# A change to a kernel

A Trainium2 kernel in Tile for eight cores. Each change is traced through the code before it is run; then its result is given, and at the end why.

## The inputs

From the reference program:

~~~python
D_MODEL = 1024
BATCH = 1
SEQ = 1024
DEPTH = 2
N_A = max(1, DEPTH // 2)
N_B = DEPTH - N_A
D_RNN = 1280
RNN_BLOCKS = 10
RNN_BW = D_RNN // RNN_BLOCKS
CONV_WIDTH = 4
LRU_C = 8.0
N_HEADS = 8
QK_NOPE = 128
QK_ROPE = 64
V_DIM = 128
KV_RANK = 256
Q_RANK = 384
ROPE_THETA = 10000.0
Q_BLOCK = 128
ATTN_SCALE = (QK_NOPE + QK_ROPE) ** -0.5
EPS = 1e-6
kernel_name = "yoco_rglru_mla_hybrid"
_drawn_inputs = setup_float32
def setup_float32(seed: int = 0) -> dict:
    key = jax.random.key(0)
    ks = jax.random.split(key, 24)
    f32 = jnp.float32
    nrm = lambda k, shape, fan_in: jax.random.normal(k, shape, f32) * (fan_in ** -0.5)
    gain = lambda k, shape: 1.0 + 0.02 * jax.random.normal(k, shape, f32)
    small = lambda k, shape: 0.01 * jax.random.normal(k, shape, f32)
    u = jax.random.uniform(ks[8], (N_A, D_RNN), f32, 0.9, 0.999)
    a0 = u ** (1.0 / LRU_C)
    lam = jnp.log(a0) - jnp.log1p(-a0)
    return {
        "x": jax.random.normal(ks[0], (BATCH, SEQ, D_MODEL), f32),
        "norm_a": gain(ks[1], (N_A, D_MODEL)),
        "w_in_a": nrm(ks[2], (N_A, D_MODEL, 2 * D_RNN), D_MODEL),
        "conv_w": nrm(ks[3], (N_A, CONV_WIDTH, D_RNN), CONV_WIDTH),
        "conv_b": small(ks[4], (N_A, D_RNN)),
        "w_rg": nrm(ks[5], (N_A, RNN_BLOCKS, RNN_BW, RNN_BW), RNN_BW),
        "b_rg": small(ks[6], (N_A, D_RNN)),
        "w_ig": nrm(ks[7], (N_A, RNN_BLOCKS, RNN_BW, RNN_BW), RNN_BW),
        "b_ig": small(ks[9], (N_A, D_RNN)),
        "lru_lambda": lam,
        "w_out_a": nrm(ks[10], (N_A, D_RNN, D_MODEL), D_RNN),
        "norm_kv": gain(ks[11], (D_MODEL,)),
        "w_dkv": nrm(ks[12], (D_MODEL, KV_RANK + QK_ROPE), D_MODEL),
        "kv_norm": gain(ks[13], (KV_RANK,)),
        "w_uk": nrm(ks[14], (KV_RANK, N_HEADS, QK_NOPE), KV_RANK),
        "w_uv": nrm(ks[15], (KV_RANK, N_HEADS, V_DIM), KV_RANK),
        "norm_b": gain(ks[16], (N_B, D_MODEL)),
        "w_in_b": nrm(ks[17], (N_B, D_MODEL, Q_RANK + N_HEADS * V_DIM), D_MODEL),
        "q_norm": gain(ks[18], (N_B, Q_RANK)),
        "w_uq": nrm(ks[19], (N_B, Q_RANK, N_HEADS, QK_NOPE + QK_ROPE), Q_RANK),
        "w_out_b": nrm(ks[20], (N_B, N_HEADS * V_DIM, D_MODEL), N_HEADS * V_DIM),
        "final_norm": gain(ks[21], (D_MODEL,)),
    }
def setup_float32(seed=0):
    import zlib
    import numpy as np
    out = dict(_drawn_inputs(seed))
    spreads = {}
    factors = {'norm_a': 5.453,
     'b_rg': 8.0,
     'b_ig': 8.0,
     'norm_kv': 8.0,
     'kv_norm': 8.0,
     'norm_b': 8.0,
     'q_norm': 8.0,
     'final_norm': 2.748}
    for name, (base, spread) in spreads.items():
        noise = np.random.default_rng([zlib.crc32(name.encode()), seed]).standard_normal(out[name].shape)
        drawn = base * np.exp(spread * noise) if base else spread * noise
        out[name] = __import__('jax').numpy.asarray(drawn.astype(out[name].dtype))
    for name, factor in factors.items():
        out[name] = (out[name] * factor).astype(out[name].dtype)
    return out
def setup_inputs():
    return {k: jnp.asarray(v).astype(jnp.bfloat16) for k, v in setup_float32(0).items()}
~~~

## The kernel

This version passes the check below.

~~~python
import numpy as np
from concourse import mybir, bass
import concourse.tile as tile
from concourse import replica_groups as rg
ACT = mybir.ActivationFunctionType
OP = mybir.AluOpType
AX = mybir.AxisListType
BF = mybir.dt.bfloat16
F32 = mybir.dt.float32
F16 = mybir.dt.float16
G8 = [list(range(8))]
ALL = ("core_a", "core_b", "hbm")
S = 1024
D = 1024
R = 1280
EPS = 1e-6
SCALE = (128 + 64) ** -0.5
MSC = 64.0
def input_shard_spec():
    return {
        "w_uk": (None, ALL, None),
        "w_uv": (None, ALL, None),
        "w_uq": (None, None, ALL, None),
        "w_rg": (None, "hbm", None, None),
        "w_ig": (None, "hbm", None, None),
        "b_rg": (None, "hbm"),
        "b_ig": (None, "hbm"),
        "lru_lambda": (None, "hbm"),
        "conv_b": (None, "hbm"),
        "conv_w": (None, None, "hbm"),
        "w_out_a": (None, "hbm", None),
    }
def _tables():
    pos = np.arange(S, dtype=np.float32)
    inv = (10000.0 ** (-np.arange(0, 64, 2, dtype=np.float32) / 64)).astype(np.float32)
    ang = (pos[:, None] * inv[None, :]).astype(np.float32)
    cos, sin = np.cos(ang).astype(np.float32), np.sin(ang).astype(np.float32)
    cos2 = np.concatenate([cos, cos], 1)
    sin2 = np.concatenate([-sin, sin], 1)
    percore = np.zeros((8, 128, 64 + 64 + 8 + 1), np.float32)
    for r in range(8):
        c, g = r // 2, r % 2
        percore[r, :, 0:64] = cos2[128 * r:128 * r + 128]
        percore[r, :, 64:128] = sin2[128 * r:128 * r + 128]
        if c:
            percore[r, :, 128 + 4 * g + c - 1] = 1.0
            percore[r, :, 136] = 1.0
    qtab = np.concatenate([cos2.T, sin2.T], 0).astype(np.float32)
    return percore, np.ascontiguousarray(qtab)
def _peer(arm, rank):
    base = arm.logical - arm.logical % 8
    phys = rg.logical_to_physical_core_id(base + rank, 0)
    ca = rg.CoreAddress.from_physical(phys)
    return ca.pnc, ca.rid, rg.get_dma_mask_from_physical(arm.pa.phys, phys)
def _engines(mask):
    return bin(mask).count("1")
def kernel(tc, ins, outs):
    nc = tc.nc
    percore, qtab = _tables()
    pc_d = nc.inline_tensor(percore, name="percore_tab")
    qt_d = nc.inline_tensor(qtab.astype(np.float16), name="qrope_tab")
    id_d = nc.inline_tensor(np.eye(128, dtype=np.float16), name="ident_tab")
    V, A, P, T, SY = nc.vector, nc.scalar, nc.gpsimd, nc.tensor, nc.sync
    E = mybir.EngineType
    with tc.sbuf_pool(name="sb", bufs=1) as sb:
        la_cm = tc.sbuf_pool(name="la", bufs=1)
        la = la_cm.__enter__()
        pa_cm = tc.psum_pool(name="pa", bufs=8)
        pp = pa_cm.__enter__()
        def bank(name, shape=(128, 512), dt=F32):
            return pp.tile(list(shape), dt, name=name, tag="bank")
        pid = SY.partition_id()
        vpid = V.partition_id()
        ppid = P.partition_id()
        pown0 = (ppid % 2) * 128
        own0 = (vpid % 2) * 128
        oth0 = 128 - own0
        xo = la.tile([128, 2, D], BF, name="xo")
        for a in range(2):
            SY.dma_start(out=xo[:, a, :], in_=ins["x"][0, bass.ds((pid // 2) * 256 + 128 * a, 128), :])
        xh = la.tile([3, D], BF, name="xh")
        SY.dma_start(out=xh[:], in_=ins["x"][0, bass.ds((((pid // 2) + 3) % 4) * 256 + 253, 3), :])
        pct = sb.tile([128, 137], F32, name="pct")
        SY.dma_start(out=pct[:], in_=pc_d[bass.ds(pid, 1), :, :].rearrange("a p f -> (a p) f"))
        lamr = la.tile([5, 128], BF, name="lamr")
        A.dma_start(out=lamr[:], in_=ins["lru_lambda"][0].rearrange("(t p) -> t p", p=128))
        ident = sb.tile([128, 128], F16, name="ident")
        A.dma_start(out=ident[:], in_=id_d[:, :])
        ones = la.tile([128, 512], BF, name="ones")
        V.memset(ones[:], 1.0)
        par = la.tile([64, 128], BF, name="par")
        V.memset(par[:], 0.0)
        par2 = la.tile([32, 128], BF, name="par2")
        V.memset(par2[:], 0.0)
        rows = {}
        def load_rows(tile_, base, lst):
            off = 0
            for eng, nm, cnt, ap in lst:
                eng.dma_start(out=tile_[off:off + cnt, :], in_=ap)
                rows[nm] = (base + off, base + off + cnt)
                off += cnt
        load_rows(par, 0, (
            (A, "na", 8, ins["norm_a"][0].rearrange("(t p) -> t p", p=128)),
            (P, "cw", 20, ins["conv_w"][0].rearrange("j (t p) -> (j t) p", p=128)),
            (A, "brg", 5, ins["b_rg"][0].rearrange("(t p) -> t p", p=128)),
            (P, "big", 5, ins["b_ig"][0].rearrange("(t p) -> t p", p=128)),
            (P, "cb", 5, ins["conv_b"][0].rearrange("(t p) -> t p", p=128)),
        ))
        load_rows(par2, 64, (
            (P, "nkv", 8, ins["norm_kv"][:].rearrange("(t p) -> t p", p=128)),
            (P, "nb", 8, ins["norm_b"][0].rearrange("(t p) -> t p", p=128)),
            (P, "kvn", 2, ins["kv_norm"][:].rearrange("(t p) -> t p", p=128)),
            (P, "qn", 3, ins["q_norm"][0].rearrange("(t p) -> t p", p=128)),
        ))
        win = la.tile([128, 8, 1280], BF, name="win")
        gcol = (pid % 2) * 640
        def load_win(c0, c1, d0):
            SY.dma_start(out=win[:, :, c0:c1],
                         in_=ins["w_in_a"][0, :, bass.ds(gcol + d0, c1 - c0)].rearrange("(k p) n -> p k n", p=128))
        wrg = la.tile([128, 5, 128], BF, name="wrg")
        wig = la.tile([128, 5, 128], BF, name="wig")
        load_win(0, 256, 0)
        load_win(256, 640, 256)
        SY.dma_start(out=wrg[:], in_=ins["w_rg"][0].rearrange("n c d -> c n d"))
        SY.dma_start(out=wig[:], in_=ins["w_ig"][0].rearrange("n c d -> c n d"))
        load_win(640, 1280, 1280)
        woa = sb.tile([128, 5, D], BF, name="woa")
        SY.dma_start(out=woa[:], in_=ins["w_out_a"][0].rearrange("(k p) n -> p k n", p=128))
        wdkv = la.tile([128, 8, 320], BF, name="wdkv")
        SY.dma_start(out=wdkv[:], in_=ins["w_dkv"][:, :].rearrange("(k p) n -> p k n", p=128))
        wib = sb.tile([128, 8, 1408], BF, name="wib")
        SY.dma_start(out=wib[:, :, 0:384], in_=ins["w_in_b"][0, :, 0:384].rearrange("(k p) n -> p k n", p=128))
        wuk = sb.tile([128, 2, 128], BF, name="wuk")
        SY.dma_start(out=wuk[:], in_=ins["w_uk"][:, 0, :].rearrange("(k p) n -> p k n", p=128))
        wuv = sb.tile([128, 2, 128], BF, name="wuv")
        SY.dma_start(out=wuv[:], in_=ins["w_uv"][:, 0, :].rearrange("(k p) n -> p k n", p=128))
        wuq = sb.tile([128, 3, 256], BF, name="wuq")
        uq = ins["w_uq"][0, :, 0, :].rearrange("(k p) n -> p k n", p=128)
        SY.dma_start(out=wuq[:, :, 0:192], in_=uq)
        SY.dma_start(out=wuq[:, :, 192:224], in_=uq[:, :, 160:192])
        SY.dma_start(out=wuq[:, :, 224:256], in_=uq[:, :, 128:160])
        SY.dma_start(out=wib[:, :, 384:896], in_=ins["w_in_b"][0, :, 384:896].rearrange("(k p) n -> p k n", p=128))
        identb = sb.tile([128, 128], BF, name="identb")
        mhalf = sb.tile([128, 2], F32, name="mhalf")
        V.memset(mhalf[:], -0.5)
        def powm(out, ms, eps=EPS):
            n, p = out.shape[1], out.shape[0]
            if eps:
                P.tensor_scalar(ms, ms, eps, None, op0=OP.add)
            P.tensor_tensor(out, ms, mhalf[0:p, 0:n], op=OP.pow)
        ms_cm = tc.manual_schedule(engines={E.Activation, E.PE, E.DVE, E.Pool, E.SP})
        ms_cm.__enter__()
        sq = sb.tile([128, D], F32, name="sq")
        sqv = la.tile([128, D], BF, name="sqv")
        ms = [la.tile([128, 1], F32, name=f"ms{a}") for a in range(2)]
        msh = la.tile([3, 1], F32, name="msh")
        sqh = la.tile([3, D], F32, name="sqh")
        V.tensor_copy(identb[:], ident[:])
        def spin(n, w=512):
            pw0 = bank("pw0")
            for k in range(n):
                T.matmul(pw0[:, 0:w], lhsT=ones[:, 0:128], rhs=ones[:, 0:w], start=True, stop=True)
        spin(5)
        plam = bank("plam", (128, 8), BF)
        T.transpose(plam[:, 0:5], lamr[:], identb[0:5, 0:5])
        lam = la.tile([128, 5], F32, name="lam")
        V.tensor_copy(lam[:], plam[:, 0:5])
        sp0 = la.tile([128, 5], F32, name="sp0")
        sp1 = la.tile([128, 5], F32, name="sp1")
        nsp = la.tile([128, 5], F32, name="nsp")
        A.activation(sp0[:], lam[:], ACT.Abs)
        A.activation(sp0[:], sp0[:], ACT.Exp, scale=-1.0)
        A.activation(sp0[:], sp0[:], ACT.Ln, bias=1.0)
        V.tensor_scalar(sp1[:], lam[:], -1.0, 0.0, op0=OP.mult, op1=OP.max)
        V.scalar_tensor_tensor(sqv[:], xo[:, 0, :], 1.0 / 1024.0, xo[:, 0, :], op0=OP.mult, op1=OP.mult, accum_out=ms[0][:])
        A.activation(sqh[:], xh[:], ACT.Square, scale=1.0 / 32.0, accum_out=msh[:])
        warm = la.tile([128, 1], F32, name="warm")
        A.activation(warm[:], mhalf[:, 0:1], ACT.Tanh)
        rstd = la.tile([128, 2], F32, name="rstd")
        rstdh = la.tile([3, 1], F32, name="rstdh")
        V.scalar_tensor_tensor(sqv[:], xo[:, 1, :], 1.0 / 1024.0, xo[:, 1, :], op0=OP.mult, op1=OP.mult, accum_out=ms[1][:])
        powm(rstd[:, 0:1], ms[0][:])
        V.tensor_scalar(ms[1][:], ms[1][:], EPS, None, op0=OP.add)
        powm(rstd[:, 1:2], ms[1][:], 0.0)
        powm(rstdh[:], msh[:])
        prm = sb.tile([128, 96], F32, name="prm")
        def prms(nm):
            a, b = rows[nm]
            return prm[:, a:b]
        spin(5)
        ppar = bank("ppar", (128, 64), BF)
        T.transpose(ppar[:], par[:], identb[0:64, 0:64])
        spin(2)
        xn = la.tile([128, 2, D], F16, name="xn")
        V.tensor_scalar(xn[:, 0, :], xo[:, 0, :], rstd[:, 0:1], None, op0=OP.mult)
        V.tensor_copy(prm[:, 0:64], ppar[:])
        V.tensor_tensor(nsp[:], sp0[:], sp1[:], op=OP.add)
        V.tensor_scalar(xn[:, 1, :], xo[:, 1, :], rstd[:, 1:2], None, op0=OP.mult)
        V.tensor_scalar(nsp[:], nsp[:], 2.0, None, op0=OP.mult)
        hb2 = la.tile([128, 10], F32, name="hb2")
        V.tensor_scalar(hb2[:], prm[:, rows["brg"][0]:rows["big"][1]], 0.5, None, op0=OP.mult)
        V.tensor_tensor(rstdh[:], rstdh[:], pct[0:3, 136:137], op=OP.mult)
        xhn = la.tile([3, D], F16, name="xhn")
        V.tensor_scalar(xhn[:], xh[:], rstdh[:], None, op0=OP.mult)
        cw = prms("cw")
        NT, TW = 5, 256
        diag = la.tile([128, 5, 4, 128], BF, name="diag")
        for t in (0, 2, 4):
            for j in range(4):
                P.tensor_scalar(diag[:, t, j, :], identb[:], cw[:, j * 5 + t:j * 5 + t + 1], None, op0=OP.mult)
        hT = la.tile([128, 8, 259], F16, name="hT")
        pts = [bank("pt", (128, 4, 256), F16) for _ in range(2)]
        for a in range(2):
            for k in range(8):
                T.transpose(pts[k // 4][:, k % 4, 128 * a:128 * a + 128], xn[:, a, 128 * k:128 * k + 128], ident[:])
        pth = bank("pth", (128, 8, 4), F16)
        spin(2, 256)
        for k in range(8):
            T.transpose(pth[:, k, 0:3], xhn[:, 128 * k:128 * k + 128], ident[0:3, 0:3])
        spin(4, 256)
        na = prms("na").unsqueeze(2)
        for h in range(2):
            V.tensor_tensor(hT[:, 2 * h:2 * h + 2, 3:259], pts[0][:, 2 * h:2 * h + 2, :], na[:, 2 * h:2 * h + 2].to_broadcast([128, 2, 256]), op=OP.mult)
        for k in range(4, 8):
            A.activation(hT[:, k, 3:259], pts[1][:, k - 4, :], ACT.Copy, scale=prms("na")[:, k:k + 1])
        V.tensor_tensor(hT[:, :, 0:3], pth[:, :, 0:3], na.to_broadcast([128, 8, 3]), op=OP.mult)
        xb = la.tile([128, NT, 259], F16, name="xb")
        xc = la.tile([128, NT, TW], F16, name="xc")
        thr = la.tile([128, NT, TW], F32, name="thr")
        thi = la.tile([128, NT, TW], F16, name="thi")
        L = la.tile([128, NT, TW], F32, name="L")
        av = la.tile([128, NT, TW], F32, name="av")
        tl = la.tile([128, NT, TW], F32, name="tl")
        sv = la.tile([128, NT, TW], F16, name="sv")
        ix = la.tile([128, NT, TW], F16, name="ix")
        qx = la.tile([128, NT, TW], F16, name="qx")
        pf = la.tile([128, NT, TW], F16, name="pf")
        bt = la.tile([128, NT, TW], F16, name="bt")
        hs = la.tile([128, NT, TW], F16, name="hs")
        sg = la.tile([128, NT, TW], F16, name="sg")
        ya = sb.tile([128, NT, 128], F16, name="ya")
        yb = sb.tile([128, NT, 128], F16, name="yb")
        yt = la.tile([128, NT, TW], F16, name="yt")
        zero = la.tile([128, TW], F16, name="zero")
        V.memset(zero[:], 0.0)
        for t in (1, 3):
            for j in range(4):
                V.tensor_scalar(diag[:, t, j, :], identb[:], cw[:, j * 5 + t:j * 5 + t + 1], None, op0=OP.mult)
        csrc = la.tile([128, 10], F32, name="csrc")
        cg = la.tile([128, 8, 10], F32, name="cg")
        def mm_xb(t):
            ps = bank("xbps")
            for k in range(8):
                T.matmul(ps[:, 0:259], lhsT=win[:, k, 128 * t:128 * t + 128], rhs=hT[:, k, :], start=(k == 0), stop=(k == 7))
            A.activation(xb[:, t, :], ps[:, 0:259], ACT.Copy)
        def mm_conv(t):
            pc = bank("pc")
            for j in range(4):
                T.matmul(pc[:, 0:TW], lhsT=diag[:, t, j, :], rhs=xb[:, t, j:j + TW], start=(j == 0), stop=(j == 3))
            V.tensor_scalar(xc[:, t, :], pc[:, 0:TW], prms("cb")[:, t:t + 1], None, op0=OP.add)
        def decay(t):
            V.scalar_tensor_tensor(qx[:, t, :], av[:, t, :], 1.0, ix[:, t, :], op0=OP.add, op1=OP.mult)
            V.tensor_tensor_scan(pf[:, t, :], av[:, t, :], zero[:], 1.0, op0=OP.mult, op1=OP.add)
        def mm_gates(t):
            pr = bank("pr")
            T.matmul(pr[:, 0:TW], lhsT=wrg[:, t, :], rhs=xc[:, t, :], start=True, stop=True)
            pi = bank("pi")
            T.matmul(pi[:, 0:TW], lhsT=wig[:, t, :], rhs=xc[:, t, :], start=True, stop=True)
            A.activation(thr[:, t, :], pr[:, 0:TW], ACT.Tanh, scale=0.5, bias=hb2[:, t:t + 1])
            A.activation(thi[:, t, :], pi[:, 0:TW], ACT.Tanh, scale=0.5, bias=hb2[:, NT + t:NT + t + 1])
            V.tensor_scalar(L[:, t, :], thr[:, t, :], 1.0, nsp[:, t:t + 1], op0=OP.add, op1=OP.mult)
            A.activation(av[:, t, :], L[:, t, :], ACT.Exp, scale=-2.0)
            A.activation(tl[:, t, :], L[:, t, :], ACT.Tanh)
            P.tensor_tensor(ix[:, t, :], thi[:, t, :], xc[:, t, :], op=OP.mult)
            P.tensor_tensor(ix[:, t, :], ix[:, t, :], xc[:, t, :], op=OP.add)
        pgs = {}
        def mm_gate(t):
            pg = bank("pg")
            for k in range(8):
                T.matmul(pg[:, 0:TW], lhsT=win[:, k, 640 + 128 * t:768 + 128 * t], rhs=hT[:, k, 3:259], start=(k == 0), stop=(k == 7))
            pgs[t] = pg
        xres = sb.tile([128, D], BF, name="xres")
        P.tensor_copy(xres[:], xo[:, bass.ds(ppid % 2, 1), :].rearrange("p a f -> p (a f)"))
        mm_xb(0)
        mm_xb(1)
        mm_conv(0)
        mm_xb(2)
        for t in range(NT):
            if t + 1 < NT:
                mm_conv(t + 1)
            mm_gates(t)
            if t:
                decay(t - 1)
            if t + 3 < NT:
                mm_xb(t + 3)
            else:
                mm_gate(t + 3 - NT)
        for t in range(3, NT):
            mm_gate(t)
        decay(NT - 1)
        ppar2 = bank("ppar2", (128, 32), BF)
        T.transpose(ppar2[:], par2[:], identb[0:32, 0:32])
        V.tensor_copy(prm[:, 64:96], ppar2[:])
        wdkvn = sb.tile([128, 8, 320], F16, name="wdkvn")
        wibn = sb.tile([128, 8, 384], F16, name="wibn")
        def fold_q(eng, ks):
            for k in ks:
                eng.tensor_scalar(wibn[:, k, :], wib[:, k, 0:384], prms("nb")[:, k:k + 1], None, op0=OP.mult)
        fold_q(P, range(0, 3))
        for t in range(NT):
            A.activation(sv[:, t, :], tl[:, t, :], ACT.Sqrt, scale=1.0 / 16.0)
        def inp(t):
            V.tensor_tensor(bt[:, t, :], sv[:, t, :], qx[:, t, :], op=OP.mult)
        inp(0)
        for t in range(NT):
            if t + 1 < NT:
                inp(t + 1)
            V.tensor_tensor_scan(hs[:, t, :], av[:, t, :], bt[:, t, :], 0.0, op0=OP.mult, op1=OP.add)
        V.tensor_copy(csrc[:, 0:5].unsqueeze(2), pf[:, :, TW - 1:TW])
        V.tensor_copy(csrc[:, 5:10].unsqueeze(2), hs[:, :, TW - 1:TW])
        with tc.collective(replica_groups=G8, shared_outs=[cg[:]], sems=1, alternate_barrier_sems=True) as cc:
            inc = cc.remote_dma_broadcast_einops(cg[:], csrc[:], remote_sem=cc.sems[0], repeat="R p f -> S p R f")
            cc.wait_inc(cc.sems[0], inc, acquire=[cg[:]])
        fence = sb.tile([1, 10], F32, name="fence")
        SY.dma_start(out=fence[:], in_=cg[0:1, 0, :])
        SY.dma_start(out=wib[:, :, 896:1408], in_=ins["w_in_b"][0, :, 896:1408].rearrange("(k p) n -> p k n", p=128))
        qt = sb.tile([128, S], F16, name="qt")
        SY.dma_start(out=qt[:], in_=qt_d[:, :])
        rx = sb.tile([128, 1], F32, name="rx")
        rx32 = sb.tile([128, 1], F32, name="rx32")
        rx2e = sb.tile([128, 1], F32, name="rx2e")
        for t in range(NT):
            tg = la.tile([128, TW], F32, name="tg", bufs=4)
            A.activation(tg[:], pgs[t][:, 0:TW], ACT.Tanh, scale=0.5)
            V.scalar_tensor_tensor(sg[:, t, :], tg[:], 1.0, pgs[t][:, 0:TW], op0=OP.add, op1=OP.mult)
        V.tensor_copy(rx[:], rstd[:, bass.ds(vpid % 2, 1)])
        V.scalar_tensor_tensor(rx2e[:], rx[:], EPS, rx[:], op0=OP.mult, op1=OP.mult)
        V.tensor_scalar(rx32[:], rx[:], 1.0 / 32.0, None, op0=OP.mult)
        for k in range(8):
            A.activation(wdkvn[:, k, :], wdkv[:, k, :], ACT.Copy, scale=prms("nkv")[:, k:k + 1])
        for k in range(3, 8):
            A.activation(wibn[:, k, :], wib[:, k, 0:384], ACT.Copy, scale=prms("nb")[:, k:k + 1])
        pw = bank("pw")
        for k in range(7):
            T.matmul(pw[:], lhsT=sg[:, 0, 0:128], rhs=woa[:, 0, 0:512], start=True, stop=True)
        poa = [bank("poa") for _ in range(2)]
        pob = [bank("pob") for _ in range(2)]
        for hh in range(2):
            T.matmul(pob[hh][:], lhsT=identb[:], rhs=xres[:, 512 * hh:512 * hh + 512], start=True, stop=False)
        ca = la.tile([128, NT, 2, 4], F32, name="ca")
        ch = la.tile([128, NT, 2, 4], F32, name="ch")
        for dst, c0 in ((ca, 0), (ch, 5)):
            for g in range(2):
                V.tensor_copy(dst[:].rearrange("p t g c -> p g t c")[:, g],
                              cg[:, :, c0:c0 + 5].rearrange("p (c g) t -> p g t c", g=2)[:, g])
        V.memset(ca[:, :, :, 0:1], 0.0)
        V.tensor_tensor_scan(ch[:].rearrange("p t g c -> p (t g c)"), ca[:].rearrange("p t g c -> p (t g c)"),
                             ch[:].rearrange("p t g c -> p (t g c)"), 0.0, op0=OP.mult, op1=OP.add)
        V.tensor_tensor(ca[:].rearrange("p t g c -> p t (g c)"), ch[:].rearrange("p t g c -> p t (g c)"),
                        pct[:, 128:136].unsqueeze(1).to_broadcast([128, NT, 8]), op=OP.mult)
        carry = la.tile([128, NT], F32, name="carry")
        V.reduce_sum(carry[:], ca[:].rearrange("p t g c -> p t (g c)"), axis=AX.X)
        def full(t):
            V.scalar_tensor_tensor(yt[:, t, :], pf[:, t, :], carry[:, t:t + 1], hs[:, t, :], op0=OP.mult, op1=OP.add)
        full(0)
        for t in range(NT):
            if t + 1 < NT:
                full(t + 1)
            V.tensor_tensor(ya[:, t, :], yt[:, t, bass.ds(oth0, 128)], sg[:, t, bass.ds(oth0, 128)], op=OP.mult)
            P.tensor_tensor(yb[:, t, :], yt[:, t, bass.ds(pown0, 128)], sg[:, t, bass.ds(pown0, 128)], op=OP.mult)
        snd = [sb.tile([128, 512], F16, name=f"snd{h}") for h in range(2)]
        rcv = [sb.tile([128, 512], F16, name=f"rcv{h}") for h in range(2)]
        for k in range(NT):
            for hh in range(2):
                T.matmul(poa[hh][:], lhsT=ya[:, k, :], rhs=woa[:, k, 512 * hh:512 * hh + 512], start=(k == 0), stop=(k == NT - 1))
        A.activation(snd[0][:], poa[0][:], ACT.Copy)
        V.tensor_copy(snd[1][:], poa[1][:])
        with tc.collective(replica_groups=G8, shared_outs=[rcv[0][:], rcv[1][:]], sems=2, alternate_barrier_sems=True) as cc:
            for arm in tc.SwitchCoreId([E.Pool], n=128):
                pnc, rid, mask = _peer(arm, (arm.logical % 8) ^ 1)
                for hh in range(2):
                    cc.remote_dma(rcv[hh][:], snd[hh][:], remote_sem=cc.sems[hh], pid=pnc, routing_id=rid, dma_engine_mask=mask)
                for hh in range(2):
                    cc.wait_inc(cc.sems[hh], _engines(mask), acquire=[rcv[hh][:]])
        x1h = sb.tile([128, D], BF, name="x1h")
        x1l = sb.tile([128, D], BF, name="x1l")
        n16 = sb.tile([128, D], F16, name="n16")
        ms2 = sb.tile([128, 2], F32, name="ms2")
        hT2 = [sb.tile([128, 4, 128], F16, name=f"hT2_{h}") for h in range(2)]
        hb = sb.tile([128, 8, 128], F16, name="hb")
        for k in range(NT):
            for hh in range(2):
                T.matmul(pob[hh][:], lhsT=yb[:, k, :], rhs=woa[:, k, 512 * hh:512 * hh + 512], start=False, stop=False)
        for hh in range(2):
            T.matmul(pob[hh][:], lhsT=ident[:], rhs=rcv[hh][:], start=False, stop=True)
        V.tensor_scalar(n16[:, 0:512], pob[0][:], rx[:], None, op0=OP.mult)
        A.activation(n16[:, 512:1024], pob[1][:], ACT.Copy, scale=rx[:])
        for hh in range(2):
            c = slice(512 * hh, 512 * hh + 512)
            pt = bank("pt2", (128, 4, 128), F16)
            for k4 in range(4):
                T.transpose(pt[:, k4, :], n16[:, 512 * hh + 128 * k4:512 * hh + 128 * k4 + 128], ident[:])
            V.tensor_copy(hT2[hh][:], pt[:])
            A.activation(sq[:, c], pob[hh][:], ACT.Square, scale=rx32[:], accum_out=ms2[:, hh:hh + 1])
        for hh in range(2):
            A.activation(x1h[:, 512 * hh:512 * hh + 512], pob[hh][:], ACT.Copy)
        msx = sb.tile([128, 1], F32, name="msx")
        V.scalar_tensor_tensor(msx[:], ms2[:, 0:1], rx2e[:], ms2[:, 1:2], op0=OP.add, op1=OP.add)
        rs1 = sb.tile([128, 1], F32, name="rs1")
        powm(rs1[:], msx[:], 0.0)
        rs1h = sb.tile([128, 1], F32, name="rs1h")
        V.tensor_scalar(rs1h[:], rs1[:], 0.5, None, op0=OP.mult)
        rtab = sb.tile([128, 128], F32, name="rtab")
        V.tensor_scalar(rtab[:], pct[:, 0:128], rs1[:], None, op0=OP.mult)
        pkv = bank("pkv")
        for k in range(8):
            T.matmul(pkv[:, 0:320], lhsT=hT2[k // 4][:, k % 4, :], rhs=wdkvn[:, k, :], start=(k == 0), stop=(k == 7))
        pq = bank("pq")
        for k in range(8):
            T.matmul(pq[:, 0:384], lhsT=hT2[k // 4][:, k % 4, :], rhs=wibn[:, k, :], start=(k == 0), stop=(k == 7))
        la_cm.__exit__(None, None, None)
        at_cm = tc.sbuf_pool(name="at", bufs=1, reuse_waits="tile")
        at = at_cm.__enter__()
        msl = at.tile([128, 2], F32, name="msl")
        rsl = at.tile([128, 2], F32, name="rsl")
        ckr = at.tile([128, 384], F16, name="ckr")
        cq = at.tile([128, 384], F16, name="cq")
        kt1 = at.tile([128, 64], F32, name="kt1")
        kt2 = at.tile([128, 64], F32, name="kt2")
        skv = at.tile([128, 3, 128], F16, name="skv")
        scq = at.tile([128, 3, 128], F16, name="scq")
        def latent(ps, n, j):
            A.activation(sq[:, 0:n], ps[:, 0:n], ACT.Square, scale=n ** -0.5, accum_out=msl[:, j:j + 1])
            V.scalar_tensor_tensor(msl[:, j:j + 1], msx[:], EPS, msl[:, j:j + 1], op0=OP.mult, op1=OP.add)
            powm(rsl[:, j:j + 1], msl[:, j:j + 1], 0.0)
        def send_t(src, dst):
            pt = bank("pt3", (128, 3, 128), F16)
            for j in range(3):
                T.transpose(pt[:, j, :], src[:, 128 * j:128 * j + 128], ident[:])
            V.tensor_copy(dst[:], pt[:])
        sgb = at.tile([128, D], F16, name="sgb")
        pgb = [bank("pgb") for _ in range(2)]
        def gate_mm(i0, i1):
            for i in range(i0, i1):
                hh, k = divmod(i, 8)
                T.matmul(pgb[hh][:], lhsT=hb[:, k, :], rhs=wib[:, k, 384 + 512 * hh:896 + 512 * hh], start=(k == 0), stop=(k == 7))
        def gate_act(hh):
            c = slice(512 * hh, 512 * hh + 512)
            tg2 = at.tile([128, 512], F32, name="tg2", bufs=2)
            A.activation(tg2[:], pgb[hh][:], ACT.Tanh, scale=rs1h[:])
            V.scalar_tensor_tensor(tg2[:], tg2[:], 1.0, pgb[hh][:], op0=OP.add, op1=OP.mult)
            P.tensor_scalar(sgb[:, c], tg2[:], rs1h[:], None, op0=OP.mult)
        gkv = at.tile([128, 3, 8, 128], F16, name="gkv")
        gq = at.tile([128, 3, 8, 128], F16, name="gq")
        with tc.collective(replica_groups=G8, shared_outs=[gkv[:], gq[:]], sems=2, alternate_barrier_sems=True) as cc:
            latent(pkv, 256, 0)
            for k in range(4):
                A.activation(hb[:, k, :], hT2[0][:, k, :], ACT.Copy, scale=prms("nb")[:, k:k + 1])
            V.tensor_tensor(kt1[:], pkv[:, 256:320], rtab[:, 0:64], op=OP.mult)
            V.tensor_tensor(kt2[:, 0:32], pkv[:, 288:320], rtab[:, 64:96], op=OP.mult)
            V.tensor_tensor(kt2[:, 32:64], pkv[:, 256:288], rtab[:, 96:128], op=OP.mult)
            V.tensor_tensor(ckr[:, 256:320], kt1[:], kt2[:], op=OP.add)
            V.tensor_tensor(ckr[:, 320:384], kt1[:], kt2[:], op=OP.add)
            gate_mm(0, 1)
            V.tensor_scalar(ckr[:, 0:256], pkv[:, 0:256], rsl[:, 0:1], None, op0=OP.mult)
            latent(pq, 384, 1)
            for k in range(4, 8):
                A.activation(hb[:, k, :], hT2[1][:, k - 4, :], ACT.Copy, scale=prms("nb")[:, k:k + 1])
            send_t(ckr, skv)
            gate_mm(1, 6)
            V.tensor_scalar(cq[:], pq[:, 0:384], rsl[:, 1:2], None, op0=OP.mult)
            send_t(cq, scq)
            i1 = cc.remote_dma_broadcast_einops(gkv[:], skv[:], remote_sem=cc.sems[0], repeat="R p t f -> S p t R f")
            i2 = cc.remote_dma_broadcast_einops(gq[:], scq[:], remote_sem=cc.sems[1], repeat="R p t f -> S p t R f")
            cc.wait_inc(cc.sems[0], i1, acquire=[gkv[:]])
            cc.wait_inc(cc.sems[1], i2, acquire=[gq[:]])
        for hh in range(2):
            c = slice(512 * hh, 512 * hh + 512)
            V.tensor_tensor(x1l[:, c], pob[hh][:], x1h[:, c], op=OP.subtract)
        gate_mm(6, 16)
        fence2 = at.tile([1, 16], F16, name="fence2")
        SY.dma_start(out=fence2[:], in_=gq[0:1, 0, 0, 0:16])
        wob = at.tile([128, 8, D], BF, name="wob")
        SY.dma_start(out=wob[:], in_=ins["w_out_b"][0].rearrange("(k p) n -> p k n", p=128))
        fn = at.tile([128, D], BF, name="fn")
        SY.dma_start(out=fn[:], in_=ins["final_norm"][:].unsqueeze(0).to_broadcast([128, D]))
        wukn = at.tile([128, 2, 128], F16, name="wukn")
        wuvn = at.tile([128, 2, 128], F16, name="wuvn")
        wuqn = at.tile([128, 3, 256], F16, name="wuqn")
        for k in range(2):
            V.tensor_scalar(wukn[:, k, :], wuk[:, k, :], prms("kvn")[:, k:k + 1], None, op0=OP.mult)
            V.tensor_scalar(wuvn[:, k, :], wuv[:, k, :], prms("kvn")[:, k:k + 1], None, op0=OP.mult)
        for k in range(3):
            V.tensor_scalar(wuqn[:, k, :], wuq[:, k, :], prms("qn")[:, k:k + 1], None, op0=OP.mult)
        vv = at.tile([128, 8, 128], F16, name="vv")
        mq = at.tile([128, 128], BF, name="mq")
        P.memset(mq[:], 0.0)
        P.affine_select(out=mq[:], in_=mq[:], pattern=[[-1, 128]], compare_op=OP.is_ge, fill=-1e30, base=0, channel_multiplier=1)
        gate_act(0)
        gate_act(1)
        kT = at.tile([128, S], F16, name="kT")
        kr = gkv[:, 2, :, :].rearrange("p r f -> p (r f)")
        qTa = at.tile([128, S], F16, name="qTa")
        qra = at.tile([128, S], F16, name="qra")
        qr = [qra[:, 128 * i:128 * i + 128] for i in range(8)]
        pa_cm.__exit__(None, None, None)
        pb_cm = tc.psum_pool(name="pb", bufs=2, reuse_waits="tile")
        pb = pb_cm.__enter__()
        def keys():
            ps = pb.tile([128, 1024], F32, name="pk", tag="s1")
            for hh in range(2):
                for k in range(2):
                    T.matmul(ps[:, 512 * hh:512 * hh + 512], lhsT=wukn[:, k, :], rhs=gkv[:, k, 4 * hh:4 * hh + 4, :].rearrange("p r f -> p (r f)"), start=(k == 0), stop=(k == 1))
            A.activation(kT[:, 0:512], ps[:, 0:512], ACT.Copy)
            V.tensor_copy(kT[:, 512:1024], ps[:, 512:1024])
        def vals():
            for hh in range(2):
                ps = pb.tile([128, 4, 128], F32, name="pv", tag="flip")
                for b4 in range(4):
                    for k in range(2):
                        T.matmul(ps[:, b4, :], lhsT=gkv[:, k, 4 * hh + b4, :], rhs=wuvn[:, k, :], start=(k == 0), stop=(k == 1))
                A.activation(vv[:, 4 * hh:4 * hh + 4, :], ps[:], ACT.Copy)
        def queries(p):
            c = slice(256 * p, 256 * p + 256)
            ps = [pb.tile([128, 512], F32, name="pqq", tag="misc") for _ in range(2)]
            for j in (1, 0):
                for k in range(3):
                    T.matmul(ps[j][:, 0:256], lhsT=wuqn[:, k, 128 * j:128 * j + 128],
                             rhs=gq[:, k, 2 * p:2 * p + 2, :].rearrange("p r f -> p (r f)"), start=(k == 0), stop=(k == 2))
            A.activation(qTa[:, c], ps[0][:, 0:256], ACT.Copy)
            V.tensor_tensor(qra[:, c], ps[1][:, 0:256], qt[:, c], op=OP.mult)
        so = at.tile([128, 8, 128], F16, name="so")
        go = at.tile([128, 8, 128], F16, name="go")
        pxs, pTs = {}, {}
        den = at.tile([128, 8], F32, name="den")
        rd = at.tile([128, 8], F32, name="rd")
        def q_of(i):
            return qTa[:, 128 * i:128 * i + 128]
        def scores(*blocks):
            pst = pb.tile([128, 1024], F32, name="s1")
            for n, i in enumerate(blocks):
                nk = (i + 1) * 128
                ps = pst[:, 512 * n:]
                npc = 1 if nk <= 512 else 2
                for pcx in range(npc):
                    k0 = 512 * pcx
                    w = min(512, nk - k0)
                    last = pcx == npc - 1
                    T.matmul(ps[:, k0:k0 + w], lhsT=q_of(i), rhs=kT[:, k0:k0 + w], start=True, stop=False)
                    T.matmul(ps[:, k0:k0 + w], lhsT=qr[i], rhs=kr[:, k0:k0 + w], start=False, stop=not last)
                    if last:
                        T.matmul(ps[:, nk - 128:nk], lhsT=identb[:], rhs=mq[:], start=False, stop=True)
            nms = []
            for n, i in enumerate(blocks):
                mx = at.tile([128, 1], F32, name="mx", bufs=4)
                V.reduce_max(mx[:], pst[:, 512 * n:512 * n + (i + 1) * 128], axis=AX.X)
                nm = at.tile([128, 1], F32, name="nm", bufs=4)
                V.tensor_scalar(nm[:], mx[:], -SCALE, None, op0=OP.mult)
                nms.append(nm)
            for n, i in enumerate(blocks):
                nk = (i + 1) * 128
                px = at.tile([128, 1024], F16, name="px", bufs=4)
                A.activation(px[:, 0:nk], pst[:, 512 * n:512 * n + nk], ACT.Exp, scale=SCALE, bias=nms[n][:], accum_out=den[:, i:i + 1])
                pxs[i] = px
        def flip(*blocks):
            pt = pb.tile([128, 8, 128], F16, name="pt5", tag="flip")
            pT = at.tile([128, 8, 128], F16, name="pT", bufs=4)
            at0 = 0
            for i in blocks:
                for j in range(i + 1):
                    T.transpose(pt[:, at0 + j, :], pxs[i][:, 128 * j:128 * j + 128], ident[:])
                pTs[i] = pT[:, at0:at0 + i + 1, :]
                at0 += i + 1
            for i in blocks:
                V.reciprocal(rd[:, i:i + 1], den[:, i:i + 1])
            V.tensor_copy(pT[:, 0:min(4, at0), :], pt[:, 0:min(4, at0), :])
            if at0 > 4:
                A.activation(pT[:, 4:at0, :], pt[:, 4:at0, :], ACT.Copy)
        def values(i):
            po = pb.tile([128, 128], F32, name="pov", tag="misc")
            for j in range(i + 1):
                T.matmul(po[:], lhsT=pTs[i][:, j, :], rhs=vv[:, j, :], start=(j == 0), stop=(j == i))
            if i % 2:
                A.activation(so[:, i, :], po[:], ACT.Copy, scale=rd[:, i:i + 1])
            else:
                V.tensor_scalar(so[:, i, :], po[:], rd[:, i:i + 1], None, op0=OP.mult)
        ob = [at.tile([128, 256], BF, name=f"ob{h}") for h in range(4)]
        gob = [at.tile([128, 8, 256], BF, name=f"gob{h}") for h in range(4)]
        for h in range(4):
            P.memset(gob[h][:], 0.0)
        keys()
        vals()
        queries(3)
        scores(7)
        scores(6)
        queries(2)
        queries(1)
        flip(7)
        scores(5)
        flip(6)
        scores(4)
        values(7)
        queries(0)
        flip(5)
        scores(3, 2)
        values(6)
        flip(4)
        scores(1, 0)
        values(5)
        flip(3, 2)
        values(4)
        flip(1, 0)
        values(3)
        values(2)
        values(1)
        values(0)
        pfs = [pb.tile([128, 512], F32, name=f"pfin{h}", tag=("s1", "s1", "flip", "flip")[h]) for h in range(4)]
        for h in range(4):
            for src, st in ((x1h, True), (x1l, False)):
                T.matmul(pfs[h][:, 0:256], lhsT=identb[:], rhs=src[:, 256 * h:256 * h + 256], start=st, stop=False)
        with tc.collective(replica_groups=G8, shared_outs=[go[:]], sems=1, alternate_barrier_sems=True) as cc:
            inc = cc.remote_dma_broadcast_einops(go[:], so[:], remote_sem=cc.sems[0], rearrange="R p S f -> S p R f")
            cc.wait_inc(cc.sems[0], inc, acquire=[go[:]])
        y2 = at.tile([128, D], F16, name="y2")
        yT = at.tile([128, 8, 128], F16, name="yT")
        for g in range(2):
            V.tensor_tensor(y2[:, 512 * g:512 * g + 512], go[:, 4 * g:4 * g + 4, :].rearrange("p r f -> p (r f)"), sgb[:, 512 * g:512 * g + 512], op=OP.mult)
            pt = pb.tile([128, 4, 128], F16, name="pt4", tag="misc")
            for k4 in range(4):
                T.transpose(pt[:, k4, :], y2[:, 512 * g + 128 * k4:512 * g + 128 * k4 + 128], ident[:])
            if g == 0:
                A.activation(yT[:, 4 * g:4 * g + 4, :], pt[:], ACT.Copy)
            else:
                V.tensor_copy(yT[:, 4 * g:4 * g + 4, :], pt[:])
        with tc.collective(replica_groups=G8, shared_outs=[g_[:] for g_ in gob], sems=4, alternate_barrier_sems=True) as cc:
            xf = at.tile([128, D], F32, name="xf")
            ms3 = at.tile([128, 4], F32, name="ms3")
            for h in range(4):
                c = slice(256 * h, 256 * h + 256)
                ps = pfs[h][:, 0:256]
                for k in range(8):
                    T.matmul(ps, lhsT=yT[:, k, :], rhs=wob[:, k, c], start=False, stop=(k == 7))
                A.activation(sq[:, c], ps, ACT.Square, scale=1.0 / 32.0, accum_out=ms3[:, h:h + 1])
                if h:
                    V.scalar_tensor_tensor(ms3[:, h:h + 1], ms3[:, h - 1:h], EPS if h == 1 else 0.0, ms3[:, h:h + 1], op0=OP.add, op1=OP.add)
                V.tensor_tensor(xf[:, c], ps, fn[:, c], op=OP.mult)
            rs3 = at.tile([128, 1], F32, name="rs3")
            powm(rs3[:], ms3[:, 3:4], 0.0)
            V.tensor_scalar(ob[0][:], xf[:, 0:256], rs3[:], None, op0=OP.mult)
            A.activation(ob[1][:], xf[:, 256:512], ACT.Copy, scale=rs3[:])
            V.tensor_scalar(ob[2][:], xf[:, 512:768], rs3[:], None, op0=OP.mult)
            V.tensor_scalar(ob[3][:], xf[:, 768:1024], rs3[:], None, op0=OP.mult)
            for arm in tc.SwitchCoreId([E.Pool], n=128):
                me = arm.logical % 8
                if me:
                    pnc, rid, mask = _peer(arm, 0)
                    for h in range(4):
                        cc.remote_dma(gob[h][:, me, :], ob[h][:], remote_sem=cc.sems[h], pid=pnc, routing_id=rid, dma_engine_mask=mask)
                else:
                    cc.wait_entry_barrier(synchronizes=[g_[:] for g_ in gob])
                    base = arm.logical
                    p0 = rg.logical_to_physical_core_id(base, 0)
                    tot = sum(_engines(rg.get_dma_mask_from_physical(rg.logical_to_physical_core_id(base + r, 0), p0)) for r in range(1, 8))
                    for h in range(4):
                        cc.wait_inc(cc.sems[h], tot, acquire=[gob[h][:]])
        ms_cm.__exit__(None, None, None)
        o3 = outs[0][0, :, :].rearrange("(r p) f -> p r f", p=128)
        for h in range(4):
            c = slice(256 * h, 256 * h + 256)
            A.dma_start(out=o3[:, 0, c], in_=ob[h][:])
            SY.dma_start(out=o3[:, 1:8, c], in_=gob[h][:, 1:8, :])
        pb_cm.__exit__(None, None, None)
        at_cm.__exit__(None, None, None)
~~~

## The check

Each version is built for the chip and then run in the instruction-level simulator with its race detector on. The run must end, and the outputs must be finite and agree with the reference within bounds. A version can fail by a data race, a semaphore race, a deadlock, NaN or inf, wrong values, a read of memory that it has not written, or a refusal by the build. The simulator fills memory that was never written with NaN and refuses most reads of bytes that still belong to an earlier tile. Tile gives a tile its slot at its first write; tiles of one tag take their slots in the order in which the code first writes them, while other ready work may be reordered; a deadlock over slots is found when the kernel is built.

## Change 1, to the kernel above

~~~diff
--- before.py
+++ after.py
@@ -43,7 +43,6 @@
         percore[r, :, 0:64] = cos2[128 * r:128 * r + 128]
         percore[r, :, 64:128] = sin2[128 * r:128 * r + 128]
         if c:
-            percore[r, :, 128 + 4 * g + c - 1] = 1.0
             percore[r, :, 136] = 1.0
     qtab = np.concatenate([cos2.T, sin2.T], 0).astype(np.float32)
     return percore, np.ascontiguousarray(qtab)
@@ -191,6 +190,11 @@
         ppar = bank("ppar", (128, 64), BF)
         T.transpose(ppar[:], par[:], identb[0:64, 0:64])
         spin(2)
+        ppar2 = bank("ppar2", (128, 32), BF)
+        T.transpose(ppar2[:], par2[:], identb[0:32, 0:32])
+        rx = sb.tile([128, 1], F32, name="rx")
+        rx32 = sb.tile([128, 1], F32, name="rx32")
+        rx2e = sb.tile([128, 1], F32, name="rx2e")
         xn = la.tile([128, 2, D], F16, name="xn")
         V.tensor_scalar(xn[:, 0, :], xo[:, 0, :], rstd[:, 0:1], None, op0=OP.mult)
         V.tensor_copy(prm[:, 0:64], ppar[:])
@@ -243,6 +247,14 @@
         yt = la.tile([128, NT, TW], F16, name="yt")
         zero = la.tile([128, TW], F16, name="zero")
         V.memset(zero[:], 0.0)
+        ca = la.tile([128, NT, 5], F32, name="ca")
+        ch = la.tile([128, NT, 5], F32, name="ch")
+        V.memset(ca[:], 0.0)
+        V.memset(ch[:], 0.0)
+        V.tensor_copy(prm[:, 64:96], ppar2[:])
+        V.tensor_copy(rx[:], rstd[:, bass.ds(vpid % 2, 1)])
+        V.scalar_tensor_tensor(rx2e[:], rx[:], EPS, rx[:], op0=OP.mult, op1=OP.mult)
+        V.tensor_scalar(rx32[:], rx[:], 1.0 / 32.0, None, op0=OP.mult)
         for t in (1, 3):
             for j in range(4):
                 V.tensor_scalar(diag[:, t, j, :], identb[:], cw[:, j * 5 + t:j * 5 + t + 1], None, op0=OP.mult)
@@ -298,9 +310,6 @@
         for t in range(3, NT):
             mm_gate(t)
         decay(NT - 1)
-        ppar2 = bank("ppar2", (128, 32), BF)
-        T.transpose(ppar2[:], par2[:], identb[0:32, 0:32])
-        V.tensor_copy(prm[:, 64:96], ppar2[:])
         wdkvn = sb.tile([128, 8, 320], F16, name="wdkvn")
         wibn = sb.tile([128, 8, 384], F16, name="wibn")
         def fold_q(eng, ks):
@@ -326,40 +335,33 @@
         SY.dma_start(out=wib[:, :, 896:1408], in_=ins["w_in_b"][0, :, 896:1408].rearrange("(k p) n -> p k n", p=128))
         qt = sb.tile([128, S], F16, name="qt")
         SY.dma_start(out=qt[:], in_=qt_d[:, :])
-        rx = sb.tile([128, 1], F32, name="rx")
-        rx32 = sb.tile([128, 1], F32, name="rx32")
-        rx2e = sb.tile([128, 1], F32, name="rx2e")
         for t in range(NT):
             tg = la.tile([128, TW], F32, name="tg", bufs=4)
             A.activation(tg[:], pgs[t][:, 0:TW], ACT.Tanh, scale=0.5)
             V.scalar_tensor_tensor(sg[:, t, :], tg[:], 1.0, pgs[t][:, 0:TW], op0=OP.add, op1=OP.mult)
-        V.tensor_copy(rx[:], rstd[:, bass.ds(vpid % 2, 1)])
-        V.scalar_tensor_tensor(rx2e[:], rx[:], EPS, rx[:], op0=OP.mult, op1=OP.mult)
-        V.tensor_scalar(rx32[:], rx[:], 1.0 / 32.0, None, op0=OP.mult)
         for k in range(8):
             A.activation(wdkvn[:, k, :], wdkv[:, k, :], ACT.Copy, scale=prms("nkv")[:, k:k + 1])
         for k in range(3, 8):
             A.activation(wibn[:, k, :], wib[:, k, 0:384], ACT.Copy, scale=prms("nb")[:, k:k + 1])
         pw = bank("pw")
-        for k in range(7):
-            T.matmul(pw[:], lhsT=sg[:, 0, 0:128], rhs=woa[:, 0, 0:512], start=True, stop=True)
+        for src in (hs, sg):
+            for t in range(NT):
+                for k in range(2):
+                    T.matmul(pw[:], lhsT=src[:, t, 128 * k:128 * k + 128], rhs=woa[:, t, 512 * k:512 * k + 512], start=True, stop=True)
+        for k in range(3):
+            T.matmul(pw[:], lhsT=sg[:, NT - 1, 0:128], rhs=woa[:, k, 0:512], start=True, stop=True)
         poa = [bank("poa") for _ in range(2)]
         pob = [bank("pob") for _ in range(2)]
         for hh in range(2):
             T.matmul(pob[hh][:], lhsT=identb[:], rhs=xres[:, 512 * hh:512 * hh + 512], start=True, stop=False)
-        ca = la.tile([128, NT, 2, 4], F32, name="ca")
-        ch = la.tile([128, NT, 2, 4], F32, name="ch")
-        for dst, c0 in ((ca, 0), (ch, 5)):
-            for g in range(2):
-                V.tensor_copy(dst[:].rearrange("p t g c -> p g t c")[:, g],
-                              cg[:, :, c0:c0 + 5].rearrange("p (c g) t -> p g t c", g=2)[:, g])
-        V.memset(ca[:, :, :, 0:1], 0.0)
-        V.tensor_tensor_scan(ch[:].rearrange("p t g c -> p (t g c)"), ca[:].rearrange("p t g c -> p (t g c)"),
-                             ch[:].rearrange("p t g c -> p (t g c)"), 0.0, op0=OP.mult, op1=OP.add)
-        V.tensor_tensor(ca[:].rearrange("p t g c -> p t (g c)"), ch[:].rearrange("p t g c -> p t (g c)"),
-                        pct[:, 128:136].unsqueeze(1).to_broadcast([128, NT, 8]), op=OP.mult)
+        cgv = cg[:].rearrange("p (c g) x -> p g x c", g=2)[:, bass.ds(vpid % 2, 1)]
+        V.tensor_copy(ca[:, :, 1:5], cgv[:, :, 0:5, :].rearrange("p g t c -> p (g t) c"))
+        V.tensor_copy(ch[:, :, 1:5], cgv[:, :, 5:10, :].rearrange("p g t c -> p (g t) c"))
+        cs = la.tile([128, NT, 5], F32, name="cs")
+        V.tensor_tensor_scan(cs[:].rearrange("p t c -> p (t c)"), ca[:].rearrange("p t c -> p (t c)"),
+                             ch[:].rearrange("p t c -> p (t c)"), 0.0, op0=OP.mult, op1=OP.add)
         carry = la.tile([128, NT], F32, name="carry")
-        V.reduce_sum(carry[:], ca[:].rearrange("p t g c -> p t (g c)"), axis=AX.X)
+        V.tensor_copy(carry[:].unsqueeze(2), cs[:, :, bass.ds(vpid // 2, 1)])
         def full(t):
             V.scalar_tensor_tensor(yt[:, t, :], pf[:, t, :], carry[:, t:t + 1], hs[:, t, :], op0=OP.mult, op1=OP.add)
         full(0)
@@ -477,7 +479,7 @@
         for hh in range(2):
             c = slice(512 * hh, 512 * hh + 512)
             V.tensor_tensor(x1l[:, c], pob[hh][:], x1h[:, c], op=OP.subtract)
-        gate_mm(6, 16)
+        gate_mm(6, 11)
         fence2 = at.tile([1, 16], F16, name="fence2")
         SY.dma_start(out=fence2[:], in_=gq[0:1, 0, 0, 0:16])
         wob = at.tile([128, 8, D], BF, name="wob")
@@ -496,39 +498,37 @@
         mq = at.tile([128, 128], BF, name="mq")
         P.memset(mq[:], 0.0)
         P.affine_select(out=mq[:], in_=mq[:], pattern=[[-1, 128]], compare_op=OP.is_ge, fill=-1e30, base=0, channel_multiplier=1)
-        gate_act(0)
-        gate_act(1)
         kT = at.tile([128, S], F16, name="kT")
         kr = gkv[:, 2, :, :].rearrange("p r f -> p (r f)")
         qTa = at.tile([128, S], F16, name="qTa")
         qra = at.tile([128, S], F16, name="qra")
         qr = [qra[:, 128 * i:128 * i + 128] for i in range(8)]
+        gate_act(0)
+        psk = [bank("pk") for _ in range(2)]
+        for hh in range(2):
+            for k in range(2):
+                T.matmul(psk[hh][:], lhsT=wukn[:, k, :], rhs=gkv[:, k, 4 * hh:4 * hh + 4, :].rearrange("p r f -> p (r f)"), start=(k == 0), stop=(k == 1))
+        A.activation(kT[:, 0:512], psk[0][:], ACT.Copy)
+        V.tensor_copy(kT[:, 512:1024], psk[1][:])
+        gate_mm(11, 16)
         pa_cm.__exit__(None, None, None)
         pb_cm = tc.psum_pool(name="pb", bufs=2, reuse_waits="tile")
         pb = pb_cm.__enter__()
-        def keys():
-            ps = pb.tile([128, 1024], F32, name="pk", tag="s1")
-            for hh in range(2):
+        def vals():
+            ps = pb.tile([128, 8, 128], F32, name="pv", tag="s1")
+            for b8 in range(8):
                 for k in range(2):
-                    T.matmul(ps[:, 512 * hh:512 * hh + 512], lhsT=wukn[:, k, :], rhs=gkv[:, k, 4 * hh:4 * hh + 4, :].rearrange("p r f -> p (r f)"), start=(k == 0), stop=(k == 1))
-            A.activation(kT[:, 0:512], ps[:, 0:512], ACT.Copy)
-            V.tensor_copy(kT[:, 512:1024], ps[:, 512:1024])
-        def vals():
-            for hh in range(2):
-                ps = pb.tile([128, 4, 128], F32, name="pv", tag="flip")
-                for b4 in range(4):
-                    for k in range(2):
-                        T.matmul(ps[:, b4, :], lhsT=gkv[:, k, 4 * hh + b4, :], rhs=wuvn[:, k, :], start=(k == 0), stop=(k == 1))
-                A.activation(vv[:, 4 * hh:4 * hh + 4, :], ps[:], ACT.Copy)
+                    T.matmul(ps[:, b8, :], lhsT=gkv[:, k, b8, :], rhs=wuvn[:, k, :], start=(k == 0), stop=(k == 1))
+            return ps
         def queries(p):
             c = slice(256 * p, 256 * p + 256)
-            ps = [pb.tile([128, 512], F32, name="pqq", tag="misc") for _ in range(2)]
+            ps = pb.tile([128, 2, 256], F32, name="pqq", tag="misc")
             for j in (1, 0):
                 for k in range(3):
-                    T.matmul(ps[j][:, 0:256], lhsT=wuqn[:, k, 128 * j:128 * j + 128],
+                    T.matmul(ps[:, j, :], lhsT=wuqn[:, k, 128 * j:128 * j + 128],
                              rhs=gq[:, k, 2 * p:2 * p + 2, :].rearrange("p r f -> p (r f)"), start=(k == 0), stop=(k == 2))
-            A.activation(qTa[:, c], ps[0][:, 0:256], ACT.Copy)
-            V.tensor_tensor(qra[:, c], ps[1][:, 0:256], qt[:, c], op=OP.mult)
+            A.activation(qTa[:, c], ps[:, 0, :], ACT.Copy)
+            V.tensor_tensor(qra[:, c], ps[:, 1, :], qt[:, c], op=OP.mult)
         so = at.tile([128, 8, 128], F16, name="so")
         go = at.tile([128, 8, 128], F16, name="go")
         pxs, pTs = {}, {}
@@ -536,7 +536,7 @@
         rd = at.tile([128, 8], F32, name="rd")
         def q_of(i):
             return qTa[:, 128 * i:128 * i + 128]
-        def scores(*blocks):
+        def score_mm(*blocks):
             pst = pb.tile([128, 1024], F32, name="s1")
             for n, i in enumerate(blocks):
                 nk = (i + 1) * 128
@@ -550,6 +550,8 @@
                     T.matmul(ps[:, k0:k0 + w], lhsT=qr[i], rhs=kr[:, k0:k0 + w], start=False, stop=not last)
                     if last:
                         T.matmul(ps[:, nk - 128:nk], lhsT=identb[:], rhs=mq[:], start=False, stop=True)
+            return pst
+        def softmax(pst, *blocks):
             nms = []
             for n, i in enumerate(blocks):
                 mx = at.tile([128, 1], F32, name="mx", bufs=4)
@@ -562,6 +564,8 @@
                 px = at.tile([128, 1024], F16, name="px", bufs=4)
                 A.activation(px[:, 0:nk], pst[:, 512 * n:512 * n + nk], ACT.Exp, scale=SCALE, bias=nms[n][:], accum_out=den[:, i:i + 1])
                 pxs[i] = px
+        def scores(*blocks):
+            softmax(score_mm(*blocks), *blocks)
         def flip(*blocks):
             pt = pb.tile([128, 8, 128], F16, name="pt5", tag="flip")
             pT = at.tile([128, 8, 128], F16, name="pT", bufs=4)
@@ -588,13 +592,17 @@
         gob = [at.tile([128, 8, 256], BF, name=f"gob{h}") for h in range(4)]
         for h in range(4):
             P.memset(gob[h][:], 0.0)
-        keys()
-        vals()
         queries(3)
-        scores(7)
-        scores(6)
+        gate_act(1)
+        s7 = score_mm(7)
+        softmax(s7, 7)
+        s6 = score_mm(6)
         queries(2)
+        softmax(s6, 6)
         queries(1)
+        pv = vals()
+        A.activation(vv[:, 0:4, :], pv[:, 0:4, :], ACT.Copy)
+        V.tensor_copy(vv[:, 4:8, :], pv[:, 4:8, :])
         flip(7)
         scores(5)
         flip(6)
@@ -618,6 +626,9 @@
         for h in range(4):
             for src, st in ((x1h, True), (x1l, False)):
                 T.matmul(pfs[h][:, 0:256], lhsT=identb[:], rhs=src[:, 256 * h:256 * h + 256], start=st, stop=False)
+        pw2 = pb.tile([128, 512], F32, name="pw2", tag="misc")
+        for k in range(7):
+            T.matmul(pw2[:], lhsT=wob[:, k, 0:128], rhs=wob[:, k, 0:512], start=True, stop=True)
         with tc.collective(replica_groups=G8, shared_outs=[go[:]], sems=1, alternate_barrier_sems=True) as cc:
             inc = cc.remote_dma_broadcast_einops(go[:], so[:], remote_sem=cc.sems[0], rearrange="R p S f -> S p R f")
             cc.wait_inc(cc.sems[0], inc, acquire=[go[:]])
~~~

### Trace

1. The hunks in order.
 - `_tables`: drops the one-hot at column `128 + 4 * g + c - 1`; column 136 stays.
 - `ppar2` transpose and the tiles `rx`, `rx32`, `rx2e` move up, next to `ppar` (tag "bank").
 - `ca` and `ch` become `[128, NT, 5]`, zeroed early; the `prm[:, 64:96]` copy and the `rx` arithmetic move up on Vector.
 - The old `ppar2` and `rx` places are deleted; the `pw` filler grows to 23 matmuls and reads `hs`.
 - The carry is rebuilt with `cgv`, a scan into `cs`, and a copy at column `vpid // 2`.
 - `gate_mm(6, 16)` is split into (6, 11) and (11, 16); `gate_act(0)` and the key projection (`psk`) go between, in pool `pa`.
 - `vals` uses one two-bank "s1" tile; `queries` one "misc" bank.
 - `scores` splits into `score_mm` and `softmax`; `gate_act(1)` moves after `queries(3)`; `vals()` follows `queries(1)`.
 - `pw2`, tag "misc", is added before the `go` collective.

2. Are the dropped table columns still read? The only reader of `pct[:, 128:136]` was the removed mask multiply. The rope reads take 0:128, and the halo takes `pct[0:3, 136:137]`, still set for c > 0. Closed.

3. Early `ppar2`. Its source `par2` is memset and loaded by four Pool DMAs before the manual schedule starts, so PE can wait for them without a Pool instruction that depends on PE. The Vector copy follows the `hT` multiplies. At `pts` the live banks are at most `ppar`, a `spin` tile, `ppar2`, two `pt`, then `pth` and another `spin`: seven of eight. `ppar2` depends on nothing later. `prms("nkv")` and `prms("nb")` are first read after that copy. No cycle appears.

4. Early `rx`. `rstd` columns are written by `powm` on Pool; `xn` already needs both on Vector before this point. `rx2e` and `rx32` read `rx` on Vector. The Trainium skill's page on VectorE warns that its drain does not make a same-engine read-after-write safe; these are ordinary tile accesses, whose dependencies Tile turns into semaphores. Closed by the tracked operands.

5. Carry arithmetic. Core r has c = r // 2, g = r % 2, and `cg` is indexed by r = 2c + g. `"p (c g) x -> p g x c"` then selects g = `vpid % 2`: shape [128, 1, 10, 4]. Slice 0:5 gives decay products and 5:10 gives end states; each lands in columns 1:5 of `[128, 5, 5]`. Column 0 is zero in both by the early memsets. For t = 0: scan element 0 = 0; element 1 = a0·0 + h0; element 2 = a1·h0 + h1; element 4 includes chunk 3. At t = 1 the zero multiplier resets the state, and likewise at t = 4. `cs[:, t, vpid // 2]` is the state before chunk c: 0 for c = 0, h0 for c = 1, h2-inclusive for c = 3. The old mask picked scan index c - 1 with nothing for c = 0. The values agree.

6. Is the grouping `"p g t c -> p (g t) c"` legal? After the slice, g steps 10 elements with count 1, t steps 1 with count 5. A count-1 axis adds no address, so the layout is expressible: t step 1, c step 20. Whether the rearrange accepts the unequal step is not in the printed lines. Output shapes match, [128, 5, 4] on both sides.

7. The `pw` filler. `src[:, t, 128 * k:128 * k + 128]` for k = 0, 1 covers 0:256 of `TW`; `woa` at t = 4 and columns 512:1024 stays in [5, 1024]. `hs` and `sg` are both F16, so operand types match the former filler. Every output is 512 fp32 columns, one bank. Five `pgs`, one `pw` and two `pob` make eight banks; `poa` needs releases by `sg`, which Vector makes without needing `poa`. The last `sg` matmuls wait for those same Vector writes. No cycle.

8. The key projection in `pa`. `gate_mm(6, 11)` runs i = 6, 7 (end of `pgb[0]`) and i = 8, 9, 10 (k = 0..2 of `pgb[1]`). `psk` opens other banks, so its start flag does not clear `pgb[1]`'s bits: the Trainium skill's PSUM page limits that clear to the bank written. i = 11..15 then finishes k = 3..7. `pob` was last read for `x1l`, `pkv` and `pq` by the latent path, all earlier in Vector order, so two banks are free. `wukn` is written before Vector reaches the `gate_act(0)` multiply. Closed.

9. `gate_act(1)` after `pa_cm.__exit__`. It reads `pgb[1]`, a `pa` tile, with `A.activation(tg2[:], pgb[hh][:], ...)` and a Vector multiply, after `pb` has been opened over the same eight banks (s1 four, flip two, misc two). Can a new tile overwrite it? Tile's release of a tile depends on all its accessors, and `pb` has `reuse_waits="tile"`, so an overlapping new tile waits for that release.

10. Can that wait cycle? On Activation the `qTa` copy of `queries(3)` precedes `gate_act(1)`. If the first "misc" slot were `pgb[1]`'s bank, PE would wait for `gate_act(1)` while Activation waits for PE. If the overlap is with an s1 or flip slot, or with the second misc slot, the next PE write comes after both engines have passed `gate_act(1)`, and nothing locks. The bank numbers follow from the free-pool choice, which is not printed. This stays an open risk, as does whether a closed pool's tile may be named at all.

11. `queries`: j = 1 completes, then j = 0 starts in the same bank. The second start clears bits, not data, so the finished group keeps its sums. Activation and Vector then read one bank; the same-bank tracker orders them. `qra` covers 256 columns each time.

12. `vals`: eight [128, 128] groups, four per bank, each complete before the next. Activation reads 0:4 (first bank), Vector 4:8 (second bank). s1 order: s7, s6, `pv`, scores(5). `pv` waits for `softmax(s7, 7)`, which needs only PE's `s7`; scores(5) waits for softmax 6, issued before `pv`'s copies. `values(7)` comes after both `vv` copies. Misc order is queries 3, 2, 1, then `values(7)`, queries 0 and the other values, each read promptly.

13. `pw2` takes a misc bank after `values(0)`, reads `wob[:, 0..6, :]` already loaded by DMA, and is never read; its release follows its own matmuls. The two `pt4` tiles then find slots. Closed.

14. Weighing: arithmetic, shapes and slot orders trace correct. The riskiest access is the late read of `pgb[1]`: a slot cycle or a use of another tile's bytes is possible, but the accessor-based release and `reuse_waits="tile"` order it except under an unfavourable bank choice. The forecast is a narrow pass, with that read as the first place to fail.

Verdict before the run: it passes the check (chance of passing: 56 in 100).

### Result

The version deadlocked.

~~~text
concourse.bass_interp.DeadlockException: Deadlock detected!
Core 0, ins I-1328, BassTilePoolBoundary (release boundary of pool pa) from kernel.py::514 deadlocked waiting for instruction I-1358, InstActivation from kernel.py::452 to complete in instruction I-1328
Core 0, ins I-1328, BassTilePoolBoundary (release boundary of pool pa) from kernel.py::514 deadlocked waiting for instruction I-1359, InstTensorScalarPtr from kernel.py::453 to complete in instruction I-1328
Core 0, ins I-1328, BassTilePoolBoundary (release boundary of pool pa) from kernel.py::514 deadlocked waiting for instruction I-2391, BassTileRelease from test.py::544 to start in instruction I-1328
Core 0, ins I-1329, BassTilePoolBoundary (alloc boundary of pool pb) from kernel.py::516 deadlocked waiting for instruction I-1328, BassTilePoolBoundary (release boundary of pool pa) from kernel.py::514 to start in instruction I-1329
Core 0, ins I-1349, InstMatmult from kernel.py::528 deadlocked waiting for instruction I-1329, BassTilePoolBoundary (alloc boundary of pool pb) from kernel.py::516 to complete in instruction I-1349
Core 0, ins I-1350, InstMatmult from kernel.py::528 deadlocked waiting for instruction I-1329, BassTilePoolBoundary (alloc boundary of pool pb) from kernel.py::516 to complete in instruction I-1350
Core 0, ins I-1350, InstMatmult from kernel.py::528 deadlocked waiting for instruction I-1349, InstMatmult from kernel.py::528 to start in instruction I-1350
Core 0, ins I-1351, InstMatmult from kernel.py:
~~~

## Trying a fix

The message shows that `pa`'s release boundary I-1328 waits for I-1358 and I-1359, at kernel.py::452 and 453, and for a tile release, I-2391, likely that of `pgb[1]`. These two are likely the activation and Vector multiply of `gate_act(1)`. `pb`'s alloc boundary I-1329 waits for I-1328, and matmul I-1349 at line 528, likely in `queries(3)`, waits for I-1329. Under the manual schedule, Activation meets that call's `qTa` copy before `gate_act(1)`, so the copy waits for matmuls that wait for it. Step 10 named this order but made it depend on one bank; the boundary covers the whole pool. The moved call set it off, and the message is cut. A repair can issue both reads ahead of `queries(3)`; placing them before `pa_cm.__exit__` also ends late use of a closed pool's tile.

~~~diff
--- before.py
+++ after.py
@@ -512,4 +512,5 @@
         V.tensor_copy(kT[:, 512:1024], psk[1][:])
         gate_mm(11, 16)
+        gate_act(1)
         pa_cm.__exit__(None, None, None)
         pb_cm = tc.psum_pool(name="pb", bufs=2, reuse_waits="tile")
@@ -594,5 +595,4 @@
             P.memset(gob[h][:], 0.0)
         queries(3)
-        gate_act(1)
         s7 = score_mm(7)
         softmax(s7, 7)
~~~

`gate_act(1)` then needs only `gate_mm(11, 16)` and `rs1h`, and nothing in `pb`, so `pa` can be released before the first query matmul. The two `tg2` buffers serve two calls, and no `pa` tile is named after its exit. No space total changes. What remains is a fault the deadlock hid, in the rebuilt carry, the `pv` tile's turn in "s1", or `pw2` in "misc"; their order and arithmetic trace clean, so a pass is likely. Chance of passing: 85 in 100.

The patched version passed the check.

The passing run confirms that `gate_act(1)` ahead of the exit removes the deadlock; the patched version was not run on a chip. For the check the patch cures the fault. It gives up one part of the change, the placing of `gate_act(1)` behind `queries(3)`. The try read the source lines of the two accessors and of I-1349 as likely. Counted from the hunk headers, lines 452 and 453 are the activation and the Vector multiply in `gate_act`, and line 528 is the matmul in `queries`. The other hunks passed together; none was tested alone.

## Why change 1 failed

The deciding rule comes from the message: the alloc boundary of `pb` waits for the release boundary of `pa`, and that one waits for the late reads of a `pa` tile. Nothing that such a read must wait for may therefore need `pb`. Under `tc.manual_schedule` this includes the work that stands ahead of the read on its own engine. Before the change, both `gate_act` calls stood before `pa_cm.__exit__`, which kept every read of `pgb` ahead of the boundary.

On a chip. The build stops while the instructions are being ordered, so no program exists and nothing reaches a chip.

The trace in hindsight. Step 9 took `reuse_waits="tile"` on `pb` to mean that only an overlapping new tile waits; the message shows that while the build orders the instructions, the alloc boundary of `pb` waits as well. Step 10 named the right pair on Activation but made the lock depend on the bank that the "misc" slot received, which does not matter. Step 14 carried that condition into a narrow pass.

The printed order was enough to distrust the change: a `pa` tile used after `pa_cm.__exit__`, behind work that needs `pb`. The boundary's exact wait is shown only by the message.

Step 7 holds in that no cycle arises: the `xres` matmuls write `pob` before any matmul writes `poa`. Step 6 left the regrouping open; the patched version keeps that line and passes, so it is accepted.

To carry over. When a change moves a tile's last read past its pool's exit under a manual schedule, check whether anything that read must wait for depends on the pool opened next over the same memory: an earlier instruction on the reader's engine, or work on another engine that the read waits for. If so, the two pool boundaries close a cycle whatever slot is chosen.
